# A change to a kernel

A Trainium2 kernel in raw Bass. Each change is traced through the code before it is run; then its result is given, and at the end why.

## The inputs

From the reference program:

~~~python
D_MODEL = 1024
BATCH = 1
SEQ = 256
DEPTH = 1
N_MOD = 6
EPS = 1e-6
GM_CHUNK = 128
GM_HEAD = 128
GM_GROUPS = D_MODEL // GM_HEAD
GM_WIDTH = GM_GROUPS * GM_HEAD
SSM_INNER = 2 * D_MODEL
SSM_HEAD_DIM = 64
SSM_HEADS = SSM_INNER // SSM_HEAD_DIM
SSM_GROUPS = 8
SSM_STATE = 128
SSM_CONV = 4
SSM_CHUNK = 128
CONV_DIM = SSM_INNER + 2 * SSM_GROUPS * SSM_STATE
D_FF = 4 * D_MODEL
IN_SIZES = (GM_WIDTH, GM_WIDTH, SSM_INNER, CONV_DIM, SSM_HEADS, D_MODEL, D_MODEL)
IN_WIDTH = sum(IN_SIZES)
DEPTH_2 = 2
N_MIXERS = 3
D_FF_2 = 2816
LN_EPS = 1e-5
DEEPNORM_ALPHA = (2 * DEPTH_2) ** 0.25
DEEPNORM_BETA = (8 * DEPTH_2) ** -0.25
A_HEADS = 8
A_HEAD_DIM = D_MODEL // A_HEADS
MOBA_BLOCK = 256
MOBA_TOPK = 3
MOBA_Q_CHUNK = 32
REL_BUCKETS = 32
REL_MAX_EXACT = REL_BUCKETS // 2
REL_MAX_DIST = 128
POOL_WINDOWS = (2, 4, 8, 16)
POOL_GROUP = D_MODEL // len(POOL_WINDOWS)
C_HEADS = 4
C_HEAD_DIM = D_MODEL // C_HEADS
C_CONV = 4
C_CHUNK = 64
_drawn_inputs = setup_inputs
def setup_inputs(seed=0):
    out = dict(first_inputs(seed))
    for name, value in second_inputs(seed + 1).items():
        if name != "x":
            out[name + "_2"] = value
    return out
def setup_inputs(seed=0):
    import zlib
    import numpy as np
    out = dict(_drawn_inputs(seed))
    spreads = {}
    factors = {'b_mod': 3.4,
     'gm_norm_w': 22.004,
     'gm_bs': 4.761,
     'conv_b': 8.0,
     'd_skip': 6.682,
     'ssm_norm_w': 6.571,
     'rel_bias_2': 4.799}
    for name, (base, spread) in spreads.items():
        noise = np.random.default_rng([zlib.crc32(name.encode()), seed]).standard_normal(out[name].shape)
        drawn = base * np.exp(spread * noise) if base else spread * noise
        out[name] = jnp.asarray(drawn.astype(out[name].dtype))
    for name, factor in factors.items():
        out[name] = (out[name] * factor).astype(out[name].dtype)
    return out
~~~

## The kernel

This version passes the check below. Parts that the changes do not touch are left out, as marked.

~~~python
import concourse.bass as bass
from concourse import mybir
from contextlib import ExitStack
F32 = mybir.dt.float32
F32R = mybir.dt.float32r
ACT = mybir.ActivationFunctionType
ALU = mybir.AluOpType
AX = mybir.AxisListType
P = 128
T = 256
TT = T // P
D = 1024
KD = D // P
CHUNK = 512
PANEL = 4 * CHUNK
BANKS = 4
RAW = 4
SPLIT = 2
EPS = 1e-6
LN_EPS = 1e-5
ALPHA = (2 * 2) ** 0.25
# ... lines 22 to 31 left out
STAGES = (
# ... lines 33 to 36 left out
    ("gu0", 8, 11, "glu"), ("down0", 22, 2, "deep"), ("qkv", 8, 6, "keep"), ("att_out", 8, 2, "deep"),
    ("gu1", 8, 11, "glu"), ("down1", 22, 2, "deep"), ("gu2", 8, 11, "glu"), ("down2", 22, 2, "deep"),
    ("pool_in", 8, 2, "keep"), ("pool_group", 2, 2, "scale"), ("pool_out", 8, 2, "deep"),
# ... lines 40 to 45 stand in the diff
    "summed": _ALL,
    "activated": ("act", "conv", "glu"),
    "posted": ("gate", "conv", "mix", "add1", "relu2", "glu", "deep", "scale"),
    "operand": ("mix", "relu2", "glu", "scale"),
}
def panels_of(stage):
    name, kb, groups, kind = stage
    return kb * groups // 4
def before(sem, stage):
    return sum(s[2] for s in STAGES[:stage] if s[3] in COUNTED[sem])
FIRST_PANEL = [sum(map(panels_of, STAGES[:n])) for n in range(len(STAGES) + 1)]
FIRST_GROUP = [sum(s[2] for s in STAGES[:n]) for n in range(len(STAGES) + 1)]
PANELS = FIRST_PANEL[-1]
COLS, _at = {}, 0
for _name, _n in (("b_mod", 48), ("gm_norm", 8), ("conv_b", 32), ("conv_w", 32 * CONV), ("ssm_norm", 16),
                  ("final", 8), ("ln_g", 48), ("ln_b", 48), ("pool_scale", 8), ("d_skip", 16)):
    COLS[_name] = _at
    _at += _n
NCOLS = _at
def two_blocks(nc, panels, x_in, c_in, cols_in, heads_in, ws_in, bs_in, wdt_in, rel_in, onehot_in, inv_in,
               skew, out):
    ctx = ExitStack()
    with ctx:
# ... lines 69 to 71 left out
        w_hi = sb("w_hi", [P, SPLIT, PANEL], F32R)
        w_lo = sb("w_lo", [P, SPLIT, PANEL], F32R)
        ev = sb("ev", [P, 2, BANKS, T])
        XS = sb("XS", [P, KD, 2, T])
        st = sb("st", [P, 4, T])
# ... lines 77 to 81 left out
        cols = sb("cols", [P, NCOLS])
        tiny = sb("tiny", [P, 2])
        mod = sb("mod", [P, 48])
        phase = ExitStack()
        H = sb("H", [P, KD, 2, T], F32R, phase)
        u_t = sb("u_t", [P, KD, T], F32, phase)
        v_t = sb("v_t", [P, KD, T], F32, phase)
        gate_a = sb("gate_a", [P, KD, T], F32, phase)
        gate_b = sb("gate_b", [P, KD, T], F32, phase)
# ... lines 91 to 137 left out
        qkv = sb("qkv", [P, 24, T], F32, attn)
# ... lines 139 to 145 left out
        PG = sb("PG", [P, KD, 2, T], F32R, pooling)
# ... lines 147 to 155 left out
        banks = ctx.enter_context(nc.psum_tensor("banks", [P, 2 * BANKS, CHUNK], F32))
        def sem(name):
            return ctx.enter_context(nc.semaphore(name))
        loaded = [sem(f"panel_loaded_{r}") for r in range(RAW)]
# ... lines 160 to 170 stand in the diff
            "y_gated y_sq y_sums y_var y_root y_f y_hi y_lo "
            "rel_loaded rel_masked rev_done rev_copied rev_stored near_loaded "
            "vt_done v_copied s_done s_biased s_max conv_tap tiny_set p_exp p_norm pt_done pt_copied o_done o_copied o_hi o_lo "
            "pool_hi pool_lo pool_f inv_loaded x_stored").split()}
        block = ctx.enter_context(nc.Block())
        xb = XS[:, :, 0, :]
        conv_w = cols[:, COLS["conv_w"]:COLS["conv_w"] + 32 * CONV].rearrange("p (g n) -> p g n", n=BANKS * CONV)
        conv_b = cols[:, COLS["conv_b"]:COLS["conv_b"] + 32].rearrange("p (g b) -> p g b", b=BANKS)
        sq = XS[:, :, 1, :]
        ev8 = ev[:, :, :, :].rearrange("p a b t -> p (a b) t")
# ... lines 181 to 187 left out
        def by_group(t):
            return t.rearrange("p (g b) t -> p g b t", b=BANKS)
# ... lines 190 to 192 left out
        def groups(eng, s, body):
            n = STAGES[s][2]
            if n >= 4 and s:
                with eng.Fori(0, n // 2) as turn:
                    body(2 * turn, 0, turn)
                    body(2 * turn + 1, 1, turn)
                if n % 2:
                    body(n - 1, 0, None)
# ... lines 201 to 206 stand in the diff
            q = FIRST_PANEL[s] + 2 * g + p + SPLIT
            place = FIRST_PANEL[s] + 2 * u + p + SPLIT
            if turn is None:
                return q, q % RAW, q % SPLIT, q // RAW
            return q, place % RAW, place % SPLIT, turn + place // RAW
        def through(s, g):
            kb = STAGES[s][1]
            return FIRST_PANEL[s] + (2 * g + 2 if kb == 8 else -(-kb * (g + 1) // 4))
        def run(eng, s, split, take_up):
# ... lines 216 to 233 stand in the diff
            sp.dma_start(c_f[:, :], c_in).then_inc(S["c_loaded"], 16)
            sp.dma_start(raw[:, 0, :], panels[0]).then_inc(loaded[0], 16)
            sp.dma_start(raw[:, 1, :], panels[1]).then_inc(loaded[1], 16)
            sp.dma_start(xb, x_in).then_inc(S["x_loaded"], 16)
            for r in range(2, RAW):
                sp.dma_start(raw[:, r, :], panels[r]).then_inc(loaded[r], 16)
            def refill(n, r):
                sp.wait_ge(panel_lo, 2 * (RAW * n + r - RAW + 1))
                sp.dma_start(raw[:, r, :], panels[RAW * n + r]).then_inc(loaded[r], 16)
            with sp.Fori(1, PANELS // RAW) as n:
                for r in range(RAW):
# ... lines 245 to 253 stand in the diff
            pool.memset(ident[:, :], 0.0).then_inc(S["consts_ready"], 1)
            pool.memset(ones[:, :], 1.0).then_inc(S["consts_ready"], 1)
# ... lines 256 to 282 left out
            pool.wait_ge(panel_used, FIRST_PANEL[INDEX["out"]])
            row = HEADS * BIAS_COLS - 1
            skewed = skew.rearrange("q n -> (q n)")[P - 1:P - 1 + P * row].rearrange("(q n) -> q n", n=row)
            for h in range(HEADS):
# ... lines 287 to 305 stand in the diff
            def stage_k8(name, operand, ready=None):
                s = INDEX[name]
                def body(g, u, turn):
                    for p in range(2):
# ... lines 310 to 320 stand in the diff
                s = INDEX[name]
                for q in range(panels_of(STAGES[s])):
                    pe.wait_ge(panel_lo, 2 * (FIRST_PANEL[s] + q + 1))
# ... lines 324 to 326 left out
                    for g, chunks in parts.items():
                        k = 4 * q + chunks[0] - g * kb
                        if k == 0:
                            psum_free(s, g)
# ... lines 331 to 337 stand in the diff
                def body(g, u, turn):
                    acc = banks[:, BANKS * ((FIRST_GROUP[s] + u) % 2), :]
                    for p in range(2):
                        pe.wait_ge(panel_lo, 2 * (FIRST_PANEL[s] + 2 * g + p + 1))
                        if p == 0:
                            psum_free(s, g)
                        sl = split_slot(s, u, p)
                        for c in range(4):
                            w = slice(c * CHUNK, c * CHUNK + CHUNK)
                            pe.matmul(acc, c_r[:, 4 * p + c, :], w_hi[:, sl, w], start=p == 0 and c == 0, stop=False)
                            last = pe.matmul(acc, c_r[:, 4 * p + c, :], w_lo[:, sl, w], start=False,
                                             stop=p == 1 and c == 3)
                        last.then_inc(panel_used, 1)
                groups(pe, s, body)
            def mod_columns(rows, first, n, s):
                pe.wait_ge(summed, FIRST_GROUP[s + 1])
                for m in range(n):
                    last = pe.matmul(banks[:, 7, first + m:first + m + 1], rows[0:2, m * P:m * P + P],
                                     ones[0:2, 0:1], start=True, stop=True)
# ... lines 357 to 364 stand in the diff
                    last = pe.matmul(to, mean_w[:, :], rhs, start=m == 0, stop=m == KD - 1)
                last.then_inc(S["stat_sums"], 1)
# ... lines 367 to 376 left out
            bias_rows()
            pe.wait_ge(S["rev_copied"], HEADS)
# ... lines 379 to 386 stand in the diff
            for m in range(KD):
                if m % 4 == 0:
# ... lines 389 to 404 left out
            stage_k8("branch_gm", YA, lambda k: pe.wait_ge(S["sgu_lo"], 4))
            stage_k8("xbc", H)
            stage_k8("z", H)
            pe.wait_ge(summed, FIRST_GROUP[INDEX["mod_rest"]])
            pe.wait_ge(S["wdt_lo"], 1)
            for t in range(TT):
                acc = banks[:, 4, t * 64:t * 64 + 64]
# ... lines 412 to 474 left out
            pe.wait_ge(S["ident_r_ready"], 1)
# ... lines 476 to 486 left out
            mod_columns(mod_row2, 16, 32, INDEX["mod_rest"])
            pe.wait_ge(S["mod_ready"], 2)
# ... lines 489 to 510 stand in the diff
                    last = pe.transpose(banks[:, h // 2, (h % 2 * TT + t) * P:(h % 2 * TT + t + 1) * P],
                                        qkv[:, 16 + h, t * P:t * P + P], ident[:, :])
# ... lines 513 to 544 left out
            stage_k8("att_out", H)
            stats(norm[0], True, "att_out")
# ... lines 547 to 554 stand in the diff
            pe.wait_ge(summed, FIRST_GROUP[s])
            for m in range(KD):
                for k in range(2):
                    at = (m // 2) * CHUNK + k * T + (m % 2) * P
                    pair = PG[:, m // 2 * 2 + k, :, :].rearrange("p a t -> p (a t)")
                    acc = banks[:, BANKS * ((FIRST_GROUP[s] + m // 4) % 2) + m % 4, :]
# ... lines 561 to 563 left out
            last.then_inc(panel_used, 1)
# ... lines 565 to 569 left out
        def _(act):
            def split(q, r, sl, turn):
                act.wait_ge(loaded[r], 16 * turn + 16)
                need(act, panel_used, q - SPLIT + 1)
# ... lines 574 to 588 stand in the diff
                def take_up(s, g, G):
                    if STAGES[s][3] != "mod":
                        correction(s, g, G)
                        post(s, g, G)
                run(act, INDEX[name], split, take_up)
            def nothing(s, g, G):
                pass
            def activate_into(func, dest):
                def post(s, g, G):
                    act.wait_ge(summed, FIRST_GROUP[s] + g + 1)
                    act.activation(by_group(dest[:, :, :])[:, g, :, :], ev[:, G, :, :], func).then_inc(activated, 1)
                return post
            def v_post(s, g, G):
# ... lines 602 to 608 stand in the diff
                    last = act.activation(by_group(xbc[:, :, :])[:, g, b, :], ev[:, G, b, :], ACT.Silu,
                                          bias=conv_b[:, g, b:b + 1])
                last.then_inc(activated, 1)
            def round_into(dest, blocks=BANKS):
                view = dest[:, :, 0, :].rearrange("p (g b) t -> p g b t", b=blocks)
                def post(s, g, G):
                    act.wait_ge(posted, before("posted", s) + g + 1)
                    act.activation(view[:, g, :, :], ev[:, G, 0:blocks, :], ACT.Copy).then_inc(operand_hi, 1)
                return post
            def glu_post(s, g, G):
                act.wait_ge(summed, FIRST_GROUP[s] + g + 1)
# ... lines 620 to 628 stand in the diff
            def root(n):
# ... lines 630 to 640 stand in the diff
            act.activation(c_s[:, :], c_f[:, :], ACT.Silu).then_inc(S["c_silu"], 1)
            act.wait_ge(S["c_silu"], 1)
            act.wait_ge(S["c_zero"], 1)
            act.activation(c_r[:, :, 0], c_s[:, :], ACT.Copy).then_inc(S["c_hi"], 1)
            split(0, 0, 0, 0)
            split(1, 1, 1, 0)
# ... lines 647 to 659 stand in the diff
            stage("gate_a", activate_into(ACT.Sigmoid, gate_a))
            stage("gate_b", activate_into(ACT.Sigmoid, gate_b))
            root(1)
            for j in range(4):
                act.wait_ge(S["sgu_vt"], j + 1)
                act.activation(v_nat[:, 2 * j:2 * j + 2, :, :].rearrange("p m t d -> p (m t d)"),
                               banks[:, 1 + j, :], ACT.Copy).then_inc(S["sgu_vcopy"], 1)
# ... lines 667 to 675 left out
            act.activation(wdt_r[:, :, 0, :], wdt[:, :, :], ACT.Copy).then_inc(S["wdt_hi"], 1)
            act.activation(ea[:, :], heads[:, 1, :], ACT.Exp).then_inc(S["dt_ea"], 1)
            act.wait_ge(S["dt_raw"], 1)
            act.activation(dtv[:, 0, :, :], banks[:, 4, 0:P].rearrange("p (t a h) -> p t a h", t=TT, a=2)[:, :, 1, :],
                           ACT.Copy).then_inc(S["dt_corr"], 1)
# ... lines 681 to 685 left out
            act.activation(cum_r[:, 0, :], banks[0:32, 6, 0:T], ACT.Copy).then_inc(S["cum_hi"], 1)
            pairs = 2 * SSM_GROUPS
            for n in range(pairs + 5):
                if n < pairs and n % 2 == 0:
# ... lines 690 to 693 left out
                    act.activation(cb[:, g % 2, :], banks[:, g % 2, 0:3 * P], ACT.Copy).then_inc(S["cb_copied"], 1)
# ... lines 695 to 697 left out
                if 2 <= n < pairs + 2:
# ... lines 699 to 702 left out
                    act.activation(sq[:, m % 4, :], xbc[:, m, :], ACT.Square).then_inc(S["y_sq"], 1)
                if n >= 4 and n % 2 == 0 and n < pairs + 4:
                    g = (n - 4) // 2
                    act.wait_ge(S["y_var"], g + 1)
                    act.activation(st[:, g % 2, :], st[:, g % 2, :], ACT.Sqrt).then_inc(S["y_root"], 1)
# ... lines 708 to 711 left out
                        .then_inc(S["y_hi"], 1)
            stage("mod_rest", nothing)
# ... lines 714 to 729 stand in the diff
                stage(f"gu{i}", glu_post)
                stage(f"down{i}", squares_post)
# ... lines 732 to 739 left out
            for h in range(HEADS + 3):
# ... lines 741 to 746 left out
                if 1 <= h <= HEADS:
# ... lines 748 to 751 left out
                    act.activation(probs_t[:, m % 2, :], banks[:, 6, 0:3 * P], ACT.Copy).then_inc(S["pt_copied"], 1)
                if h >= 3:
                    m = h - 3
                    act.wait_ge(S["o_copied"], m + 1)
                    act.activation(H[:, m, 0, :], o_t[:, m % 2, :], ACT.Copy).then_inc(S["o_hi"], 1)
# ... lines 757 to 762 left out
            act.activation(PG[:, :, 0, :], pooled[:, :, :], ACT.Copy).then_inc(S["pool_hi"], 1)
# ... lines 764 to 768 left out
        def _(vec):
            steps = [0]
            def step(ins):
                steps[0] += 1
                ins.then_inc(vec_step, 1)
                vec.wait_ge(vec_step, steps[0])
            def split(q, r, sl, turn):
                for half in range(2):
                    w = slice(half * PANEL // 2, (half + 1) * PANEL // 2)
                    vec.wait_ge(panel_hi, 2 * q + half + 1)
                    vec.tensor_tensor(w_lo[:, sl, w], raw[:, r, w], w_hi[:, sl, w], ALU.subtract).then_inc(panel_lo, 1)
            def take_sum(s, g, G, dest=None):
                vec.wait_ge(corrected, before("corrected", s) + g + 1)
                to = ev[:, G, :, :] if dest is None else dest
                vec.tensor_tensor(to, banks[:, BANKS * G:BANKS * G + BANKS, 0:T], ev[:, G, :, :], ALU.add)\
# ... lines 784 to 789 stand in the diff
                        vec.wait_ge(panel_used, through(s, g))
                        vec.tensor_copy(dest[0:2, g, :], banks[0:2, BANKS * G, :]).then_inc(summed, 1)
                        return
                    take_sum(s, g, G, None if dest is None else by_group(dest[:, :, :])[:, g, :, :])
                    post(s, g, G)
                run(vec, INDEX[name], split, take_up)
            def nothing(s, g, G):
                pass
            def lo_into(dest, blocks=BANKS):
                view = dest.rearrange("p (g b) a t -> p g b a t", b=blocks)
                def post(s, g, G):
                    vec.wait_ge(operand_hi, before("operand", s) + g + 1)
                    vec.tensor_tensor(view[:, g, :, 1, :], ev[:, G, 0:blocks, :], view[:, g, :, 0, :], ALU.subtract)\
                        .then_inc(operand_lo, 1)
                return post
            def glu_post(s, g, G):
                vec.wait_ge(activated, before("activated", s) + g + 1)
                vec.scalar_tensor_tensor(ev[:, G, 0:2, :], ev[:, G, 0:2, :], 0.5, ev[:, G, 2:4, :], ALU.mult, ALU.mult)\
                    .then_inc(posted, 1)
                lo_into(HH[:, 0:22, :, :], 2)(s, g, G)
            def relu2_post(s, g, G):
                own_sum(s, g)
# ... lines 812 to 830 stand in the diff
                vec.tensor_tensor(a, a, ev[:, G, :, :], ALU.mult).then_inc(posted, 1)
            def mix_post(s, g, G):
# ... lines 833 to 835 left out
                vec.tensor_tensor(e, e, by_group(gate_a[:, :, :])[:, g, :, :], ALU.add).then_inc(posted, 1)
                lo_into(MX[:, :, :, :])(s, g, G)
            def scale_post(s, g, G):
                own_sum(s, g)
                for b in range(BANKS):
                    at = COLS["pool_scale"] + BANKS * g + b
                    last = vec.tensor_scalar(ev[:, G, b, :], ev[:, G, b, :], cols[:, at:at + 1], None, ALU.mult)
                last.then_inc(posted, 1)
                lo_into(H[:, :, :, :])(s, g, G)
            def variance(n, mean, eps, stage=None):
                vec.wait_ge(S["stat_sums"], n + 1)
                b = stat_bank(stage)
                if mean:
# ... lines 849 to 851 left out
                    vec.tensor_scalar(st[:, 1, :], st[:, 1, :], 0.0, eps, ALU.max, ALU.add).then_inc(S["stat_var"], 1)
                else:
                    vec.tensor_scalar(st[:, 1, :], banks[:, b, T:2 * T], eps, None, ALU.add).then_inc(S["stat_var"], 1)
            def inverse_root(n, mean=False):
# ... lines 856 to 883 stand in the diff
                                       cols[:, COLS["b_mod"] + first:COLS["b_mod"] + first + count], ALU.add))
                vec.tensor_scalar(mod[:, scales:scales + 8], mod[:, scales:scales + 8], 1.0, None, ALU.add)\
# ... lines 886 to 889 left out
            vec.tensor_tensor(c_r[:, :, 1], c_s[:, :], c_r[:, :, 0], ALU.subtract).then_inc(S["c_lo"], 1)
# ... lines 891 to 904 left out
            for g in range(2):
                v4 = by_group(v_t[:, :, :])[:, g, :, :]
                step(vec.tensor_tensor(v4, v4, over_blocks(st[:, 2, :]), ALU.mult))
                for b in range(BANKS):
                    m = BANKS * g + b
                    at = COLS["gm_norm"] + m
# ... lines 911 to 966 left out
            for n in range(pairs + 7):
# ... lines 968 to 977 left out
                if n < pairs:
# ... lines 979 to 981 left out
                    for r in range(2):
                        h = 2 * n + r
                        for t, (at, size) in enumerate(((0, T), (T, P))):
                            vec.tensor_scalar(decay(n)[:, 3 * P * r + at:3 * P * r + at + size],
                                              banks[:, 3 + n % 2, r * T + t * P:r * T + T],
                                              ncum[:, t, h:h + 1], 0.0, ALU.add, ALU.min).then_inc(S["seg_done"], 1)
                if 1 <= n <= pairs:
# ... lines 989 to 992 left out
                    vec.tensor_tensor(two, two, cb[:, m // 2 % 2, :].unsqueeze(1).to_broadcast([P, 2, 3 * P]),
                                      ALU.mult).then_inc(S["m_done"], 1)
                if 2 <= n <= pairs + 1:
                    m = n - 2
                    at = COLS["d_skip"] + m
# ... lines 998 to 1000 left out
                    vec.tensor_tensor(xbc[:, m, :], xbc[:, m, :], z_t[:, m, :], ALU.mult).then_inc(S["y_gated"], 1)
                if n >= 4 and n % 2 == 0 and n < pairs + 4:
                    g = (n - 4) // 2
                    vec.wait_ge(S["y_sums"], g + 1)
                    vec.tensor_scalar(st[:, g % 2, :], banks[:, 7, 0:T], EPS, None, ALU.add).then_inc(S["y_var"], 1)
                if 5 <= n < pairs + 5 and n % 2 == 1:
# ... lines 1007 to 1009 left out
                    for m in (2 * g, 2 * g + 1):
                        at = COLS["ssm_norm"] + m
                        vec.scalar_tensor_tensor(xbc[:, m, :], xbc[:, m, :], cols[:, at:at + 1], st[:, 2 + g % 2, :],
                                                 ALU.mult, ALU.mult).then_inc(S["y_f"], 1)
                if 6 <= n < pairs + 6 and n % 2 == 0:
# ... lines 1015 to 1017 left out
                    vec.tensor_tensor(YB[:, two, 1, :], xbc[:, two, :], YB[:, two, 0, :], ALU.subtract)\
                        .then_inc(S["y_lo"], 1)
# ... lines 1020 to 1031 stand in the diff
            norms = [3]
            def layer_norm(stage_name, i, last=False):
                k = norms[0]
                at = KD * i
                variance(k + 1, True, LN_EPS, stage_name)
                inverse_root(k + 1, True)
                apply_norm(k, xb, cols[:, COLS["ln_g"] + at:COLS["ln_g"] + at + KD],
                           cols[:, COLS["ln_b"] + at:COLS["ln_b"] + at + KD], True, not last)
# ... lines 1040 to 1046 stand in the diff
            vec.wait_ge(S["near_loaded"], 16 * HEADS)
            for h in range(HEADS + 4):
                if h < HEADS:
# ... lines 1050 to 1062 left out
                    vec.tensor_scalar(sm[:, h, 2:4], sm[:, h, 0:2], -1.0, None, ALU.mult).then_inc(S["s_max"], 1)
# ... lines 1064 to 1076 left out
                    vec.tensor_copy(o_t[:, m % 2, :], banks[:, 7, 0:T]).then_inc(S["o_copied"], 1)
                if h >= 4:
                    m = h - 4
# ... lines 1080 to 1086 stand in the diff
            stage("pool_in", nothing, pu)
            own_sum(INDEX["pool_in"], 1)
            src, reach = pu, 1
            for w in range(4):
# ... lines 1091 to 1093 left out
                src, reach = pw[:, w, :, :], 2 * reach
            vec.wait_ge(S["inv_loaded"], 16)
            edge = max(WINDOWS)
            for w, width in enumerate(WINDOWS):
# ... lines 1098 to 1101 left out
                                       inv[:, w, :].unsqueeze(1).to_broadcast([P, 2, edge]), ALU.mult))
                last = vec.tensor_tensor(pooled[:, b, 0:edge], pooled[:, b, 0:edge], pu[:, b, 0:edge], ALU.subtract)
            last.then_inc(S["pool_f"], 1)
# ... lines 1105 to 1111 stand in the diff
    import numpy as np
    import concourse.bacc as bacc
    from concourse.bass_utils import run_bass_kernel_spmd as launch
    f = {n: np.asarray(a) for n, a in inputs.items()}
    def chunks(w):
# ... lines 1117 to 1123 left out
    gu, down = f["ffn_w_gu_2"], f["ffn_w_down_2"]
# ... lines 1125 to 1137 left out
    cols = np.concatenate([
# ... lines 1139 to 1171 left out
~~~

## The check

Each version is built for the chip and then run in the instruction-level simulator with its race detector on. The run must end, and the outputs must be finite and agree with the reference within bounds. A version can fail by a data race, a semaphore race, a deadlock, NaN or inf, wrong values, a read of memory that it has not written, or a refusal by the build. The simulator fills memory that was never written with NaN and refuses most reads of bytes that still belong to an earlier tile.

## Change 1, to the kernel above

~~~diff
--- before.py
+++ after.py
@@ -40,6 +40,7 @@
     ("gu3", 8, 11, "glu"), ("down3", 22, 2, "deep"),
 )
 INDEX = {s[0]: n for n, s in enumerate(STAGES)}
+NORMED = ("out", "ff2", "down0", "att_out", "down1", "down2", "pool_out", "down3")
 _ALL = ("mod", "act", "gate", "conv", "mix", "add1", "relu2", "glu", "deep", "keep", "scale")
 COUNTED = {
     "corrected": _ALL[1:],
@@ -160,11 +161,12 @@
         panel_hi, panel_lo, panel_used = sem("panel_hi"), sem("panel_lo"), sem("panel_used")
         corrected, summed, activated = sem("corrected"), sem("summed"), sem("activated")
         posted, operand_hi, operand_lo = sem("posted"), sem("operand_hi"), sem("operand_lo")
+        bank_done, bank_corr, bank_sum, bank_x = (sem(f"bank_{n}") for n in ("done", "corrected", "summed", "x"))
         act_step = sem("act_step")
         vec_step = sem("vec_step")
         S = {n: sem(n) for n in (
             "x_loaded params_loaded c_loaded late_loaded consts_ready c_silu c_hi c_lo c_zero mod_cols mod_ready "
-            "squares stat_sums stat_var stat_root norm_y norm_hi norm_lo ident_r_ready "
+            "squares stat_sums stat_var stat_root norm_scaled norm_y norm_hi norm_lo norm_x ident_r_ready "
             "sgu_vn sgu_vt sgu_vcopy sgu_mix sgu_y sgu_hi sgu_lo ws_masked "
             "wdt_hi wdt_lo dt_raw dt_corr dt_y dt_exp dt_one dt_ln dt_ea dt_a cum_done cum_got cum_hi cum_lo "
             "cb_done cb_copied cb_masked xt_done xdt_done row_done seg_done exp_done m_done y_done "
@@ -201,6 +203,10 @@
             else:
                 for g in range(n):
                     body(g, g % 2, None)
+        def by_bank(s, g):
+            return STAGES[s][0] in NORMED and isinstance(g, int) and g == STAGES[s][2] - 1
+        def bank_count(s, b):
+            return (BANKS - 1) * NORMED.index(STAGES[s][0]) + b + 1
         def split_slot(s, u, p):
             return (FIRST_PANEL[s] + 2 * u + p) % SPLIT
         def ahead(s, g, u, turn, p):
@@ -216,18 +222,25 @@
             kb, n = STAGES[s][1:3]
             if kb == 8:
                 def body(g, u, turn):
-                    for p in range(2):
-                        split(*ahead(s, g, u, turn, p))
-                    take_up(s, g, (FIRST_GROUP[s] + u) % 2)
+                    split(*ahead(s, g, u, turn, 0))
+                    last = isinstance(g, int) and g == n - 1
+                    if last:
+                        take_up(s, g, (FIRST_GROUP[s] + u) % 2)
+                    split(*ahead(s, g, u, turn, 1))
+                    if not last:
+                        take_up(s, g, (FIRST_GROUP[s] + u) % 2)
                 groups(eng, s, body)
                 return
             for q in range(FIRST_PANEL[s], FIRST_PANEL[s + 1]):
                 a = q + SPLIT
-                if a < PANELS:
+                last = q == FIRST_PANEL[s + 1] - 1
+                if a < PANELS and not last:
                     split(a, a % RAW, a % SPLIT, a // RAW)
                 for g in range(n):
                     if through(s, g) == q + 1:
                         take_up(s, g, (FIRST_GROUP[s] + g) % 2)
+                if a < PANELS and last:
+                    split(a, a % RAW, a % SPLIT, a // RAW)
         @block.sync
         def _(sp):
             sp.dma_start(cols[:, :], cols_in).then_inc(S["params_loaded"], 16)
@@ -245,9 +258,11 @@
                     refill(n, r)
             for q in range(PANELS // RAW * RAW, PANELS):
                 refill(q // RAW, q % RAW)
-            sp.wait_ge(S["norm_y"], KD * 9)
-            sp.dma_start(out, xb).then_inc(S["x_stored"], 16)
-            sp.wait_ge(S["x_stored"], 16)
+            for g in range(2):
+                sp.wait_ge(S["norm_x"], KD * 5 + BANKS * (g + 1))
+                half = slice(BANKS * g, BANKS * g + BANKS)
+                sp.dma_start(out[:, half, :], xb[:, half, :]).then_inc(S["x_stored"], 16)
+            sp.wait_ge(S["x_stored"], 32)
         @block.gpsimd
         def _(pool):
             pool.memset(c_r[:, :, :].bitcast(F32), 0.0).then_inc(S["c_zero"], 1)
@@ -287,19 +302,31 @@
                 pool.dma_start(near[:, h, :], skewed[:, h * BIAS_COLS:h * BIAS_COLS + T]).then_inc(S["near_loaded"], 16)
             pool.wait_ge(panel_used, FIRST_PANEL[INDEX["ff1"]])
             pool.dma_start(inv[:, :, :], inv_in).then_inc(S["inv_loaded"], 16)
+            for i in range(5):
+                for m in range(KD):
+                    pool.wait_ge(S["norm_lo"], KD * (3 + i) + m + 1)
+                    at = COLS["ln_b"] + KD * i + m
+                    pool.tensor_scalar(xb[:, m, :], xb[:, m, :], cols[:, at:at + 1], None, ALU.add)\
+                        .then_inc(S["norm_x"], 1)
         @block.tensor
         def _(pe):
-            def products(group_u, panel_slot, operand, k, starts, stops, banks_of=range(BANKS), chunks=range(4)):
-                for b in banks_of:
+            def products(group_u, panel_slot, operand, k, starts, stops, chunks=range(4), ready=None, each=None):
+                order = [(b, c) for b in range(BANKS) for c in chunks]
+                if ready is not None:
+                    order.sort(key=lambda bc: bc[1])
+                for b, c in order:
                     acc = banks[:, BANKS * group_u + b, :]
-                    for c in chunks:
-                        at = c * CHUNK + b * P
-                        kk = k + c - chunks[0]
-                        pair = operand[:, kk, :, :].rearrange("p a t -> p (a t)")
-                        pe.matmul(acc, w_hi[:, panel_slot, at:at + P], pair,
-                                  start=starts and c == chunks[0], stop=False)
-                        last = pe.matmul(acc[:, 0:T], w_lo[:, panel_slot, at:at + P], pair[:, 0:T],
-                                         start=False, stop=stops and c == chunks[-1])
+                    at = c * CHUNK + b * P
+                    kk = k + c - chunks[0]
+                    if ready is not None and b == 0:
+                        ready(kk + 1)
+                    pair = operand[:, kk, :, :].rearrange("p a t -> p (a t)")
+                    pe.matmul(acc, w_hi[:, panel_slot, at:at + P], pair,
+                              start=starts and c == chunks[0], stop=False)
+                    last = pe.matmul(acc[:, 0:T], w_lo[:, panel_slot, at:at + P], pair[:, 0:T],
+                                     start=False, stop=stops and c == chunks[-1])
+                    if each is not None and b < BANKS - 1 and c == chunks[-1]:
+                        last.then_inc(each, 1)
                 return last
             def psum_free(s, g):
                 need(pe, summed, FIRST_GROUP[s] + g - 1)
@@ -310,11 +337,22 @@
                         pe.wait_ge(panel_lo, 2 * (FIRST_PANEL[s] + 2 * g + p + 1))
                         if p == 0:
                             psum_free(s, g)
-                        if ready is not None and isinstance(g, int) and g == 0:
-                            ready(4 * p + 4)
-                        products((FIRST_GROUP[s] + u) % 2, split_slot(s, u, p), operand, 4 * p, p == 0, p == 1)\
+                        first = isinstance(g, int) and g == 0
+                        products((FIRST_GROUP[s] + u) % 2, split_slot(s, u, p), operand, 4 * p, p == 0, p == 1,
+                                 ready=ready if first else None, each=bank_done if p and by_bank(s, g) else None)\
                             .then_inc(panel_used, 1)
-                groups(pe, s, body)
+                n = STAGES[s][2]
+                if ready is None or n < 4:
+                    groups(pe, s, body)
+                    return
+                body(0, 0, None)
+                with pe.Fori(0, (n - 1) // 2) as turn:
+                    body(2 * turn + 1, 1, turn)
+                    body(2 * turn + 2, 0, turn)
+                if n % 2 == 0:
+                    body(n - 1, 1, None)
+            def norm_block(n):
+                return lambda k: pe.wait_ge(S["norm_lo"], KD * n + k)
             def operand_of(name, blocks):
                 return lambda k: pe.wait_ge(operand_lo, before("operand", INDEX[name]) + -(-k // blocks))
             def stage_long(name, operand, kb, ready):
@@ -331,7 +369,8 @@
                         if g == 0:
                             ready(k + len(chunks))
                         last = products((FIRST_GROUP[s] + g) % 2, (FIRST_PANEL[s] + q) % SPLIT, operand, k,
-                                        k == 0, k + len(chunks) == kb, chunks=chunks)
+                                        k == 0, k + len(chunks) == kb, chunks=chunks,
+                                        each=bank_done if k + len(chunks) == kb and by_bank(s, g) else None)
                     last.then_inc(panel_used, 1)
             def stage_mod(name):
                 s = INDEX[name]
@@ -357,8 +396,7 @@
                 last.then_inc(S["mod_cols"], 1)
             def stats(n, mean, stage=None):
                 for m in range(KD):
-                    if m % 4 == 0:
-                        pe.wait_ge(S["squares"], 2 * n + m // 4 + 1)
+                    pe.wait_ge(S["squares"], KD * n + m + 1)
                     rhs = XS[:, m, :, :].rearrange("p a t -> p (a t)") if mean else sq[:, m, :]
                     b = stat_bank(stage)
                     to = banks[:, b, :] if mean else banks[:, b, T:2 * T]
@@ -379,8 +417,8 @@
             pe.wait_ge(S["c_lo"], 1)
             stage_mod("mod_norm")
             mod_columns(mod_row, 0, 16, INDEX["mod_norm"])
-            pe.wait_ge(S["norm_lo"], 2)
-            for name in ("u", "v", "gate_a", "gate_b"):
+            stage_k8("u", H, norm_block(0))
+            for name in ("v", "gate_a", "gate_b"):
                 stage_k8(name, H)
             pe.wait_ge(summed, FIRST_GROUP[INDEX["branch_gm"]])
             stats(1, False)
@@ -489,22 +527,17 @@
             stage_long("branch_ssm", YB, 16, lambda k: pe.wait_ge(S["y_lo"], k // 2))
             stage_k8("out", MX, operand_of("branch_ssm", 4))
             stats(2, False, "out")
-            pe.wait_ge(S["norm_lo"], 4)
-            stage_k8("ff1", H)
+            stage_k8("ff1", H, norm_block(1))
             stage_long("ff2", HH, 32, operand_of("ff1", 4))
             stats(3, False, "ff2")
             norm = [4]
-            def normed():
-                pe.wait_ge(S["norm_lo"], 2 * (norm[0] - 1))
             def feed_forward(i):
-                normed()
-                stage_k8(f"gu{i}", H)
+                stage_k8(f"gu{i}", H, norm_block(norm[0] - 2))
                 stage_long(f"down{i}", HH, 22, operand_of(f"gu{i}", 2))
                 stats(norm[0], True, f"down{i}")
                 norm[0] += 1
             feed_forward(0)
-            normed()
-            stage_k8("qkv", H)
+            stage_k8("qkv", H, norm_block(norm[0] - 2))
             pe.wait_ge(summed, FIRST_GROUP[INDEX["att_out"]])
             for h in range(HEADS):
                 for t in range(TT):
@@ -547,8 +580,7 @@
             norm[0] += 1
             feed_forward(1)
             feed_forward(2)
-            normed()
-            stage_k8("pool_in", H)
+            stage_k8("pool_in", H, norm_block(norm[0] - 2))
             s = INDEX["pool_group"]
             pe.wait_ge(S["pool_lo"], 1)
             pe.wait_ge(panel_lo, 2 * (FIRST_PANEL[s] + 1))
@@ -574,15 +606,33 @@
                 for half in range(2):
                     w = slice(half * PANEL // 2, (half + 1) * PANEL // 2)
                     act.activation(w_hi[:, sl, w], raw[:, r, w], ACT.Copy).then_inc(panel_hi, 1)
+            def square(s, g, b):
+                if b < BANKS - 1:
+                    act.wait_ge(bank_x, bank_count(s, b))
+                else:
+                    act.wait_ge(posted, before("posted", s) + g + 1)
+                act.activation(sq[:, BANKS * g + b, :], xb[:, BANKS * g + b, :], ACT.Square).then_inc(S["squares"], 1)
             def correction(s, g, G):
                 kind = STAGES[s][3]
-                act.wait_ge(panel_used, through(s, g))
                 if kind in ("gate", "conv", "add1", "deep"):
                     need(act, posted, before("posted", s) + g - 1)
                 elif kind in COUNTED["operand"]:
                     need(act, operand_lo, before("operand", s) + g - 1)
                 elif kind == "keep":
                     need(act, summed, FIRST_GROUP[s] + g - 1)
+                if by_bank(s, g):
+                    for b in range(BANKS):
+                        if b < BANKS - 1:
+                            act.wait_ge(bank_done, bank_count(s, b))
+                        else:
+                            act.wait_ge(panel_used, through(s, g))
+                        act.activation(ev[:, G, b, :], banks[:, BANKS * G + b, T:CHUNK], ACT.Copy)\
+                            .then_inc(bank_corr if b < BANKS - 1 else corrected, 1)
+                        if b:
+                            square(s, g, b - 1)
+                    square(s, g, BANKS - 1)
+                    return
+                act.wait_ge(panel_used, through(s, g))
                 act.activation(ev[:, G, :, :], banks[:, BANKS * G:BANKS * G + BANKS, T:CHUNK], ACT.Copy)\
                     .then_inc(corrected, 1)
             def stage(name, post):
@@ -602,7 +652,7 @@
                 activate_into(ACT.Gelu_apprx_tanh, v_t)(s, g, G)
                 act.wait_ge(activated, before("activated", s) + g + 1)
                 act.activation(by_group(sq)[:, g, :, :], by_group(v_t[:, :, :])[:, g, :, :], ACT.Square)\
-                    .then_inc(S["squares"], 1)
+                    .then_inc(S["squares"], BANKS)
             def conv_post(s, g, G):
                 act.wait_ge(posted, before("posted", s) + g + 1)
                 for b in range(BANKS):
@@ -620,9 +670,11 @@
                 act.activation(ev[:, G, 0:2, :], ev[:, G, 0:2, :], ACT.Silu).then_inc(activated, 1)
                 round_into(HH, 2)(s, g, G)
             def squares_post(s, g, G):
+                if by_bank(s, g):
+                    return
                 act.wait_ge(posted, before("posted", s) + g + 1)
                 act.activation(by_group(sq)[:, g, :, :], by_group(xb)[:, g, :, :], ACT.Square)\
-                    .then_inc(S["squares"], 1)
+                    .then_inc(S["squares"], BANKS)
             act.wait_ge(S["tiny_set"], 1)
             def load_table(func):
                 act.activation(tiny[:, 1:2], tiny[:, 0:1], func).then_inc(act_step, 1)
@@ -630,11 +682,14 @@
                 load_table(ACT.Sqrt)
                 act.wait_ge(S["stat_var"], n + 1)
                 act.activation(st[:, 1, :], st[:, 1, :], ACT.Sqrt).then_inc(S["stat_root"], 1)
-            def norm_rounded(k, src):
-                for g in range(2):
-                    act.wait_ge(S["norm_y"], KD * k + BANKS * (g + 1))
-                    act.activation(by_group(H[:, :, 0, :])[:, g, :, :], by_group(src)[:, g, :, :], ACT.Copy)\
-                        .then_inc(S["norm_hi"], 1)
+            def norm_rounded(k, src, bias):
+                for m in range(KD):
+                    act.wait_ge(S["norm_y"], KD * k + m + 1)
+                    if bias is None:
+                        ins = act.activation(H[:, m, 0, :], src[:, m, :], ACT.Copy)
+                    else:
+                        ins = act.activation(H[:, m, 0, :], src[:, m, :], ACT.Identity, bias=bias[:, m:m + 1])
+                    ins.then_inc(S["norm_hi"], 1)
             act.wait_ge(S["consts_ready"], 7)
             act.activation(ident_r[:, :], ident[0:32, 0:32], ACT.Copy).then_inc(S["ident_r_ready"], 1)
             act.wait_ge(S["c_loaded"], 16)
@@ -647,13 +702,13 @@
             act.wait_ge(S["x_loaded"], 16)
             for g in range(2):
                 act.activation(by_group(sq)[:, g, :, :], by_group(xb)[:, g, :, :], ACT.Square)\
-                    .then_inc(S["squares"], 1)
+                    .then_inc(S["squares"], BANKS)
             root(0)
             for h in range(HEADS):
                 act.wait_ge(S["rev_done"], h + 1)
                 act.activation(rev[:, h, :], banks[:, 1 + h % 2, :], ACT.Copy).then_inc(S["rev_copied"], 1)
             stage("mod_norm", nothing)
-            norm_rounded(0, ev8)
+            norm_rounded(0, ev8, mod[:, 0:8])
             stage("u", activate_into(ACT.Gelu_apprx_tanh, u_t))
             stage("v", v_post)
             act.wait_ge(S["rev_stored"], 16)
@@ -714,16 +769,17 @@
             stage("branch_ssm", round_into(MX))
             stage("out", squares_post)
             root(2)
-            norm_rounded(1, ev8)
+            norm_rounded(1, ev8, mod[:, 24:32])
             stage("ff1", round_into(HH))
             stage("ff2", squares_post)
             root(3)
-            norm_rounded(2, xb)
+            norm_rounded(2, xb, None)
             norms = [3]
             def layer_norm(last=False):
                 root(norms[0] + 1)
                 if not last:
-                    norm_rounded(norms[0], xb)
+                    at = COLS["ln_b"] + KD * (norms[0] - 3)
+                    norm_rounded(norms[0], xb, cols[:, at:at + KD])
                 norms[0] += 1
             def feed_forward(i, last=False):
                 load_table(ACT.Silu)
@@ -784,6 +840,19 @@
                     .then_inc(summed, 1)
             def own_sum(s, g):
                 vec.wait_ge(summed, FIRST_GROUP[s] + g + 1)
+            def bank_post(s, g, G, b, new_x):
+                last = b == BANKS - 1
+                e = ev[:, G, b, :]
+                if last:
+                    vec.wait_ge(corrected, before("corrected", s) + g + 1)
+                else:
+                    vec.wait_ge(bank_corr, bank_count(s, b))
+                vec.tensor_tensor(e, banks[:, BANKS * G + b, 0:T], e, ALU.add).then_inc(summed if last else bank_sum, 1)
+                if last:
+                    own_sum(s, g)
+                else:
+                    vec.wait_ge(bank_sum, bank_count(s, b))
+                new_x(BANKS * g + b, e).then_inc(posted if last else bank_x, 1)
             def stage(name, post, dest=None):
                 def take_up(s, g, G):
                     if STAGES[s][3] == "mod":
@@ -812,19 +881,27 @@
                 vec.scalar_tensor_tensor(ev[:, G, :, :], ev[:, G, :, :], 0.0, ev[:, G, :, :], ALU.max, ALU.mult)\
                     .then_inc(posted, 1)
                 lo_into(HH[:, :, :, :])(s, g, G)
-            def deep_post(s, g, G):
-                own_sum(s, g)
-                x = by_group(xb)[:, g, :, :]
-                vec.scalar_tensor_tensor(x, x, ALPHA, ev[:, G, :, :], ALU.mult, ALU.add).then_inc(posted, 1)
-            def add_gated(col):
-                def post(s, g, G):
+            def deep_x(m, e):
+                return vec.scalar_tensor_tensor(xb[:, m, :], xb[:, m, :], ALPHA, e, ALU.mult, ALU.add)
+            def gated_x(col):
+                def new_x(m, e):
+                    return vec.scalar_tensor_tensor(xb[:, m, :], e, mod[:, col + m:col + m + 1], xb[:, m, :],
+                                                    ALU.mult, ALU.add)
+                return new_x
+            def stage_x(name, new_x, biased=0):
+                def take_up(s, g, G):
+                    if biased:
+                        vec.wait_ge(S["norm_x"], KD * biased)
+                    if by_bank(s, g):
+                        for b in range(BANKS):
+                            bank_post(s, g, G, b, new_x)
+                        return
+                    take_sum(s, g, G)
                     own_sum(s, g)
                     for b in range(BANKS):
-                        m = BANKS * g + b
-                        last = vec.scalar_tensor_tensor(xb[:, m, :], ev[:, G, b, :], mod[:, col + m:col + m + 1],
-                                                        xb[:, m, :], ALU.mult, ALU.add)
+                        last = new_x(BANKS * g + b, ev[:, G, b, :])
                     last.then_inc(posted, 1)
-                return post
+                run(vec, INDEX[name], split, take_up)
             def gate_post(s, g, G):
                 own_sum(s, g)
                 a = by_group(gate_a[:, :, :])[:, g, :, :]
@@ -856,28 +933,36 @@
                 vec.wait_ge(S["stat_root"], n + 1)
                 step(vec.reciprocal(st[:, 2, :], st[:, 1, :]))
                 if mean:
-                    step(vec.tensor_tensor(st[:, 3, :], st[:, 0, :], st[:, 2, :], ALU.mult))
+                    step(vec.scalar_tensor_tensor(st[:, 3, :], st[:, 0, :], -1.0, st[:, 2, :], ALU.mult, ALU.mult))
             def over_blocks(row):
                 return row.unsqueeze(1).to_broadcast([P, BANKS, T])
             def apply_norm(k, dest, scale, bias, mean, operand=True):
-                def lo(g):
-                    vec.wait_ge(S["norm_hi"], 2 * k + g + 1)
-                    vec.tensor_tensor(H[:, BANKS * g:BANKS * g + BANKS, 1, :], dest[:, BANKS * g:BANKS * g + BANKS, :],
-                                      H[:, BANKS * g:BANKS * g + BANKS, 0, :], ALU.subtract).then_inc(S["norm_lo"], 1)
-                for g in range(2):
-                    e = ev[:, g, :, :]
-                    step(vec.tensor_tensor(e, by_group(xb)[:, g, :, :], over_blocks(st[:, 2, :]), ALU.mult))
-                    if g and operand:
-                        lo(0)
-                    if mean:
-                        step(vec.tensor_tensor(e, e, over_blocks(st[:, 3, :]), ALU.subtract))
-                    for b in range(BANKS):
-                        m = BANKS * g + b
-                        vec.tensor_scalar(dest[:, m, :], ev[:, g, b, :], scale[:, m:m + 1],
-                                          0.0 if bias is None else bias[:, m:m + 1], ALU.mult, ALU.add)\
-                            .then_inc(S["norm_y"], 1)
-                if operand:
-                    lo(1)
+                def scaled(m):
+                    vec.scalar_tensor_tensor(dest[:, m, :], xb[:, m, :], scale[:, m:m + 1], st[:, 2, :], ALU.mult,
+                                             ALU.mult).then_inc(S["norm_scaled" if mean else "norm_y"], 1)
+                def centred(m):
+                    vec.wait_ge(S["norm_scaled"], KD * (k - 3) + m + 1)
+                    vec.scalar_tensor_tensor(dest[:, m, :], st[:, 3, :], scale[:, m:m + 1], dest[:, m, :], ALU.mult,
+                                             ALU.add).then_inc(S["norm_y"], 1)
+                def lo(m):
+                    vec.wait_ge(S["norm_hi"], KD * k + m + 1)
+                    if bias is None:
+                        ins = vec.tensor_tensor(H[:, m, 1, :], dest[:, m, :], H[:, m, 0, :], ALU.subtract)
+                    else:
+                        ins = vec.scalar_tensor_tensor(H[:, m, 1, :], dest[:, m, :], bias[:, m:m + 1], H[:, m, 0, :],
+                                                       ALU.add, ALU.subtract)
+                    ins.then_inc(S["norm_lo"], 1)
+                def biased(m):
+                    vec.wait_ge(S["norm_y"], KD * k + m + 1)
+                    vec.tensor_scalar(dest[:, m, :], dest[:, m, :], bias[:, m:m + 1], None, ALU.add)\
+                        .then_inc(S["norm_x"], 1)
+                for m in range(KD + 2):
+                    if m < KD:
+                        scaled(m)
+                    if mean and 1 <= m <= KD:
+                        centred(m - 1)
+                    if m >= 2:
+                        (lo if operand else biased)(m - 2)
             def mod_taken(n, first, count, scales):
                 vec.wait_ge(S["mod_cols"], n)
                 step(vec.tensor_tensor(mod[:, first:first + count], banks[:, 7, first:first + count],
@@ -1020,12 +1105,12 @@
             stage("mod_rest", None, mod_row2[:, :].rearrange("p (g n) -> p g n", n=CHUNK))
             mod_taken(2, 16, 32, 32)
             stage("branch_ssm", mix_post)
-            stage("out", add_gated(16))
+            stage_x("out", gated_x(16))
             variance(2, False, EPS, "out")
             inverse_root(2)
             apply_norm(1, ev8, mod[:, 32:40], mod[:, 24:32], False)
             stage("ff1", relu2_post)
-            stage("ff2", add_gated(40))
+            stage_x("ff2", gated_x(40))
             variance(3, False, EPS, "ff2")
             inverse_root(3)
             apply_norm(2, xb, cols[:, COLS["final"]:COLS["final"] + KD], None, False)
@@ -1040,7 +1125,7 @@
                 norms[0] += 1
             def feed_forward(i, ln, last=False):
                 stage(f"gu{i}", glu_post)
-                stage(f"down{i}", deep_post)
+                stage_x(f"down{i}", deep_x, norms[0] - 3)
                 layer_norm(f"down{i}", ln, last)
             feed_forward(0, 0)
             stage("qkv", nothing, qkv)
@@ -1080,7 +1165,7 @@
                     vec.wait_ge(S["o_hi"], m + 1)
                     vec.tensor_tensor(H[:, m, 1, :], o_t[:, m % 2, :], H[:, m, 0, :], ALU.subtract)\
                         .then_inc(S["o_lo"], 1)
-            stage("att_out", deep_post)
+            stage_x("att_out", deep_x, norms[0] - 3)
             layer_norm("att_out", 1)
             feed_forward(1, 2)
             feed_forward(2, 3)
@@ -1105,7 +1190,7 @@
             vec.wait_ge(S["pool_hi"], 1)
             vec.tensor_tensor(PG[:, :, 1, :], pooled[:, :, :], PG[:, :, 0, :], ALU.subtract).then_inc(S["pool_lo"], 1)
             stage("pool_group", scale_post)
-            stage("pool_out", deep_post)
+            stage_x("pool_out", deep_x, norms[0] - 3)
             layer_norm("pool_out", 4)
             feed_forward(3, 5, last=True)
 def kernel(**inputs):
~~~

### Trace

1. The diff, in order.
 - `NORMED`, `by_bank` and `bank_count` name eight stages and number three counts each. Four `bank_*` semaphores and `norm_scaled`, `norm_x` are added.
 - `run` moves a split behind the last `take_up` of a stage.
 - SP stores `out` in two halves. Pool adds `ln_b` into `xb`.
 - `products` can order by chunk and signals `each`. `stage_k8` peels group 0. `norm_block` waits on `norm_lo`.
 - `stats` counts `squares` by block.
 - ACT: per-bank correction and squares, and `norm_rounded` with a bias.
 - DVE: `bank_post`, `stage_x`, and a rewritten `apply_norm`.

2. Can the moved split starve PE? For kb 8, group n-1 as an int: split of q=F+2g+2, then `take_up`, then split of F+2g+3. The second needs `panel_used` F+2g+2, exactly what `take_up` already waits for. PE's panels for this last group were split during the group before. The next stage's panel 0 is ready, and its panel 1 follows `take_up`, whose waits name no later panel. ACT and DVE use the same `run`, so `panel_hi` and `panel_lo` keep their order. With n = 11 the last body is `body(10, 0, None)`, same result. For `pool_group` (one panel) both `take_up` calls precede the split and need only that panel. No cycle appears.

3. Do the peeled PE loops cover every group? n=11: 0, then turns 0..4 giving 1..10. n=6: 0, 1..4, then 5. n=8: 0, 1..6, then 7. Parity u matches g mod 2 each time, so bank half and `split_slot` match the original. Stages of n=2 use `groups`.

4. Is chunk-major order safe in PSUM? Each of four banks gets its own `start` at c=0, and a different bank's start does not clear its bits, since the Trainium skill's PSUM page confines the zero region to one bank. The stable sort leaves (3, last chunk) as the returned instruction, so `panel_used` still ends the panel. In the first group `ready(kk + 1)` reaches 8 by the end.

5. Signals from `each`: the operand order is bank-major in the last group, because `ready` is only for g=0 while `by_bank` needs g=1. Bank b increments after its last chunk. For down, kb=22: the final panel gives k=18 and length 4, so the sum is 22. `NORMED` follows stage order: out waits 1,2,3, ff2 4,5,6, down3 22,23,24. The tensor page says matmuls complete in program order, so these counts mean finished banks.

6. Can ACT and DVE block each other in the bank path? ACT: corr0, corr1, square0 (needs bank_x 1), corr2, square1, corr3, square2, square3 (needs `posted`). DVE: bank 0 needs only corr0, gives bank_sum then bank_x. Bank 3 uses `corrected`, `summed` and `posted` once each, preserving the old totals. ACT reads bank b+1 while DVE reads b. DVE waits for corr b first, and PE has left b. No shared bank at one time.

7. Does the stats bank collide? `stat_bank` is left out. Before, stats began once group 0's squares were in, while group 1 could still be evacuated; now it again begins after four counts from group 0. The access that could meet group 1's banks is no earlier relative to those reads.

8. `squares`: every norm gives 8: 4+4 in the starting pair, `v_post` 4+4, and for `NORMED` 4 for g=0 plus four ones. `stats(n)` waits 8n+m+1. An increment of 4 on an ACT instruction is new. The Trainium skill's overview lists compute increments of 1; whether the builder refuses 4 is not shown. This remains a small doubt about the build.

9. Norm numbering: PE blocks are u 0, ff1 1, gu0 2, qkv 3, gu1 4, gu2 5, pool_in 6, gu3 7. DVE's k is 0,1,2 then down0 3, att_out 4, down1 5, down2 6, pool_out 7, down3 8. They match. `norm_scaled` starts at k=3, wait 1, and at k=8 ends at 48.

10. Pipeline in `apply_norm`: m=0 scaled; m=1 scaled, centred(0); m=2 scaled, centred(1), lo(0); m=9 lo(7). centred waits for its scaled. lo waits `norm_hi`, whose ACT producer waited `norm_y`, so the in-place write is visible. Values: x·scale·r plus (−mean·r)·scale; hi rounds that plus bias, and lo is (dest+bias)−hi. The algebra is the old result. `st[:, 3]` has its minus sign and goes through `step`.

11. Who touches `xb` around Pool? Pool's wait 8(3+i)+m+1 on `norm_lo` follows DVE's read of block m, and that followed ACT's read. att_out waits `norm_x` 8, down1 16, down2 24, pool_out 32, down3 40. down0 waits none and k=2 has no bias, which fits. Pool's operands are SBUF only. Its parameters were loaded before the DVE chain that leads here.

12. Does `norm_x` mix increments? DVE's `biased` starts only after down3 waited for 40, all of Pool's. SP waits 44 and 48, each met by DVE blocks in order, then stores the half no one writes again. `x_stored` is waited at its full 32.

13. `ev8` as a norm destination for k=0,1: may the next ACT correction overwrite it early? It waits for the first group's panels, and PE's first group waited for all eight `norm_lo`, after the last read of `ev8`. In the other direction, DVE writes `ev8` after `stat_sums`, behind `posted` and all squares. H hi is written after `panel_used` of every earlier reader. Closed.

14. Other ev reuse: deep and gated kinds still need `posted`, incremented at bank 3; banks 0..2 were met through bank_x. The biases `mod[:, 0:8]` and `[24:32]` read by ACT are ordered through `norm_y`, and the k=1 DVE call names the same columns. The k=0 DVE call is left out.

15. Weighing: no race, cycle or changed value was found. The riskiest new access is Pool's in-place add on `xb`, closed by `pool.wait_ge(S["norm_lo"], KD * (3 + i) + m + 1)` before it and `vec.wait_ge(S["norm_x"], KD * biased)` after. The increments of 4 leave the main doubt, at the build. The forecast is a pass.

Verdict before the run: it passes the check (chance of passing: 84 in 100).

### Result

The version passed the check.

## Why change 1 passed

A near version deadlocked:

~~~text
DeadlockException: Deadlock detected!
simulate(): machine quiescent with 26 timeline(s) still parked — deadlock:
  core 0 I-11122: parked on SemWait { wait: SyncWait { sync_type: semaphore, id: 107, ant_name: Some("corrected"), wait_mode: sem_ge_imm, wait_value: Some(87), wait_reg: None }, receive_overhead_ns: 7 }
  core 0 I-11495: parked on SemWait { wait: SyncWait { sync_type: semaphore, id: 105, ant_name: Some("panel_lo"), wait_mode: sem_ge_reg, wait_value: None, wait_reg: Some("SP_tmp_78") }, receive_overhead_ns: 0 }
[cut]
~~~

From that version to this one:

~~~diff
--- before.py
+++ after.py
@@ -235,11 +235,11 @@
                 a = q + SPLIT
                 last = q == FIRST_PANEL[s + 1] - 1
-                if last:
-                    take_up(s, n - 1, (FIRST_GROUP[s] + n - 1) % 2)
-                if a < PANELS:
+                if a < PANELS and not last:
                     split(a, a % RAW, a % SPLIT, a // RAW)
-                for g in range(n - 1):
+                for g in range(n):
                     if through(s, g) == q + 1:
                         take_up(s, g, (FIRST_GROUP[s] + g) % 2)
+                if a < PANELS and last:
+                    split(a, a % RAW, a % SPLIT, a // RAW)
         @block.sync
         def _(sp):
~~~

The fragile place is `run` for stages whose groups do not end on separate panels. `pool_group` has `kb` 2 and two groups, so one panel, and `through(s, g)` equals q + 1 for g = 0 and for g = 1.

This version iterates `for g in range(n):` before the last split, so ACT and DVE both take group 0 and then group 1. The split that was moved behind needs no more than that one panel.

The near version called `take_up(s, n - 1, ...)` first and left group 0 to `for g in range(n - 1):`. On that single panel DVE would wait in `take_sum` for `before("corrected", s) + 2` after ACT had made only one new increment. ACT would then stand in `round_into` at `posted`, which needs two. Neither reaches group 0.

The message shows `corrected` parked at 87. The printed stages from `gu0` through `pool_in` add 49 counted groups. 87 is the second group of `pool_group` if the earlier stages add 36, which their partly unprinted table makes likely. The `panel_lo` wait is likely a follower: SP's refill.

The deciding rule comes from the code: counts of the form `before(...) + g + 1` require groups in ascending order.

The trace in hindsight. The forecast was right. Step 2 decided the relevant part: both `pool_group` calls precede the split and need only that panel. It did not say that they run as 0, then 1, which is what the near version broke. Step 7 is too wide. It rested on the left-out `stat_bank`, and the products m = 4 to 6 can now start before all of group 1 is evacuated, where they used to wait for all of group 1's squares. Its "no earlier" holds only for the products m = 0 to 3 and m = 7. Step 14 left the k = 0 call unseen. The result settles the doubt of step 8: the build and simulator accept increments of 4 on `squares`. It says nothing about how a chip treats them.

To carry over. When a change moves the last group's take-up relative to a panel's split, run the stage where one panel finishes several groups and check that every engine still takes them in the order its `g + 1` waits assume.
